# A change to a kernel

A Trainium2 kernel in raw Bass. Each change is traced through the code before it is run; then its result is given, and at the end why.

## The inputs

From the reference program:

~~~python
D_MODEL = 2048
BATCH = 1
SEQ = 256
DEPTH = 1
CHUNK = 64
Q_BLOCK = 128
N_MIXERS = 3
RMS_EPS = 1e-6
SB_HEADS = 16
SB_HEAD_DIM = D_MODEL // SB_HEADS
HG_HEADS = 16
HG_KEY_DIM = D_MODEL // HG_HEADS
HG_VAL_DIM = D_MODEL // HG_HEADS
HG_WIDTH = HG_HEADS * HG_KEY_DIM
MLA_HEADS = 16
MLA_NOPE = 128
MLA_ROPE = 64
MLA_V = 128
MLA_Q_RANK = 768
MLA_KV_RANK = 512
ROPE_THETA = 10000.0
D_FF = 4 * D_MODEL
MIX_WIDTH = D_MODEL
POOL_WIDTH = MIX_WIDTH // 2
POOL_WINDOWS = (2, 4, 8, 16)
POOL_GROUPS = len(POOL_WINDOWS)
POOL_GROUP_DIM = POOL_WIDTH // POOL_GROUPS
NSA_HEADS = 16
NSA_HEAD_DIM = (MIX_WIDTH - POOL_WIDTH) // NSA_HEADS
NSA_KV_GROUPS = 4
NSA_Q_PER_KV = NSA_HEADS // NSA_KV_GROUPS
KV_WIDTH = NSA_KV_GROUPS * NSA_HEAD_DIM
N_BRANCH = 3
CMP_BLOCK = 32
CMP_STRIDE = 16
CMP_HIDDEN = 256
SEL_BLOCK = 64
N_SEL = 8
WINDOW = 512
FORCE_SCORE = 1e4
IN_SPLITS = (POOL_WIDTH, NSA_HEADS * NSA_HEAD_DIM) + (KV_WIDTH,) * 6 + (NSA_HEADS * N_BRANCH,)
REL_BUCKETS = 32
def setup_inputs(seed=0):
    out = dict(first_inputs(seed))
    for name, value in second_inputs(seed + 1).items():
        if name != "x":
            out[name + "_2"] = value
    return out
def setup_inputs(seed=0):
    import zlib
    import numpy as np
    out = dict(_drawn_inputs(seed))
    spreads = {}
    factors = {'mix_norm_w_2': 2.977,
     'q_norm_w_2': 8.0,
     'k_norm_w_2': 8.0,
     'cmp_k_pos_2': 5.661,
     'cmp_k_b1_2': 35.467,
     'cmp_v_b1_2': 64.0,
     'pool_scale_2': 8.637,
     'ffn_norm_w_2': 16.879,
     'ple_norm_w_2': 64.0,
     'rel_bias_2': 2.975,
     'cmp_v_pos_2': 8.0}
    for name, (base, spread) in spreads.items():
        noise = np.random.default_rng([zlib.crc32(name.encode()), seed]).standard_normal(out[name].shape)
        drawn = base * np.exp(spread * noise) if base else spread * noise
        out[name] = __import__('jax').numpy.asarray(drawn.astype(out[name].dtype))
    for name, factor in factors.items():
        out[name] = (out[name] * factor).astype(out[name].dtype)
    return out
~~~

## The kernel

This version passes the check below. Parts that the changes do not touch are left out, as marked.

~~~python
from contextlib import ExitStack
import numpy as np
import concourse.bass as bass
from concourse import mybir
P = 128
F32 = mybir.dt.float32
U32 = mybir.dt.uint32
ALU = mybir.AluOpType
ACT = mybir.ActivationFunctionType
AX_X = mybir.AxisListType.X
S = 256
D = 2048
# ... lines 13 to 22 left out
G, R, DK = 4, 4, 64
CMP_L, CMP_S, CMP_H = 32, 16, 256
NCMP = S // CMP_S - CMP_L // CMP_S + 1
# ... lines 26 to 36 left out
def sums_of(jobs):
    return sum(2 if j in WIDE else 1 for j in jobs)
# ... lines 39 to 52 left out
X = {}
_n = 0
for _name, _count in _uses:
    X[_name] = _n
    _n += _count
def landed(j, q, d=0):
    return 16 * (j + 1 + (j >= J_CMP)) + 16 * d
def used(j, d=0):
    return 4 + 8 * (j + 1) + 8 * d
def win_width(n):
    return WIN_REST if WIN_BLOCKS[n] == 7 else 512
def pool_use(g):
    return X["pool"] + g - 1 if g else X["pool0"]
# ... lines 66 to 76 stand in the diff
    tri = (k >= q).astype(np.float32)
    ones = np.ones((P, P), np.float32)
    flip = (k + q == P - 1).astype(np.float32)
    strict = np.where(k < q, 0.0, NEG).astype(np.float32)
    neg = np.concatenate([strict, np.zeros((P, P), np.float32), strict], axis=1)
    iota = np.broadcast_to(np.arange(TOPK, dtype=np.float32), (P, TOPK))
    cst = np.concatenate([ident, tri, ones, flip, neg, iota], axis=1)
    band = np.zeros((S, 4, S), np.float32)
    for g, w in enumerate((2, 4, 8, 16)):
        for t in range(S):
            lo = max(t + 1 - w, 0)
            band[lo:t + 1, g, t] = np.float32(1.0) / np.float32(t + 1 - lo)
            band[t, g, t] -= 1.0
# ... lines 90 to 102 left out
def build(nc, a, out, line_dram):
    with ExitStack() as ctx:
        def sem(name):
            return ctx.enter_context(nc.semaphore(name))
# ... lines 107 to 124 left out
        big, big_at = place("big", 16384)
# ... lines 126 to 144 left out
        qnw = place("qnw", DK)[0]
        knw = place("knw", DK)[0]
# ... lines 147 to 150 left out
        nrm = place("nrm", 3 * 64)[0]
# ... lines 152 to 176 left out
        H_ = (v3(hTh, 0, 32, S), v3(hTl, 0, 32, S))
        qT, kT, V = v3(big, 0, 4, S), v3(big, 1024, 4, S), v3(big, 2048, MT, 512)
        tri_r, ones_r = sums_r[:, 0:P], sums_r[:, P:2 * P]
        sph, spl = v3(sps, 0, 4, TRI_W), v3(sps, 4 * TRI_W, 4, TRI_W)
        sphf = v3(sps[:, :].bitcast(F32), 0, 4, TRI_W)
        zm, ee, sp, at = (v3(big, 3072 + n * 1536, 4, TRI_W) for n in range(4))
        O_ = (v3(hTl, 1024, KC, S), v3(tmp_r, 0, KC, S))
        hTlf = hTl[:, :].bitcast(F32)
        U = v3(big, 0, MT, POOL_W)
        qn = big[:, 2048:4096].rearrange("p (m j r l d) -> p m j r l d", m=MT, j=2, r=R, l=2)
        qn3 = v3(big, 2048, MT * 16, DK)
        qTa = v3(big, 4096, 8, S)
        kvc = v3(big, 6144, MT, 1024)
# ... lines 190 to 196 stand in the diff
        Vcm = v3(big, 3584, G, DK)
        kcB = v3(big, 3840, 2, 2 * CPAD)
        kc2 = v3(big, 3968, 2, DK)
        flat = [tmp[:, v * 1024:(v + 1) * 1024].rearrange("p (l g c) -> p l g c", l=16, g=G) for v in range(2)]
        hid_rows = gbc[:, 1536:1792]
        mixT = v3(gbc, 0, 8, S)
        csc = big[:, 0:512].rearrange("p (l q r j c) -> p l q r j c", l=2, q=MT, r=R, j=2)
        csc3 = v3(big, 0, 32, CPAD)
        cex3 = v3(big, 512, 32, CPAD)
        Pc = big[:, 1024:2048].rearrange("p (q r g c) -> p q r g c", q=MT, r=R, g=G)
        Pc3 = v3(big, 1024, 8, P)
        sA = [v3(tmp, n * 512, 2, S) for n in range(4)]
        pA = [v3(tmp, 2048 + n * 512, 4, P) for n in range(2)] + [v3(big, 2048 + n * 512, 4, P) for n in range(2)]
        ob = v3(big, 0, MT, POOL_W)
        ot = v3(big, 3072, 8, DK)
# ... lines 212 to 234 left out
        bs = nrm[:, 0:12]
# ... lines 236 to 266 left out
        aux_evac = [sem(f"aux_evac{b}") for b in range(4)]
# ... lines 268 to 292 left out
        dve_link = sem("dve_link")
# ... lines 294 to 311 left out
        lg_done = sem("lg_done")
        s_ready = sem("s_ready")
        e_ready = sem("e_ready")
# ... lines 315 to 318 left out
        pv_done = sem("pv_done")
        o_added = sem("o_added")
# ... lines 321 to 350 left out
        def wait_aux_free(pe, k, more=0):
            if k >= 4:
                pe.wait_ge(aux_evac[k % 4], k // 4 + more)
        def wait_aux_evac(eng, k, more=0):
            eng.wait_ge(aux_evac[k % 4], k // 4 + 1 + more)
        def wait_acc_evac(eng, n, more=0):
            eng.wait_ge(acc_evac[n % 2], 2 * (n // 2) + 4 + more)
        block = ctx.enter_context(nc.Block())
        @block.sync
        def _(sp):
# ... lines 361 to 364 left out
            def job(j, w, n0, k0=0, width=512, d=0):
                rows = w.rearrange("(c p) n -> p c n", p=P)
                for q in range(4):
                    unit(j, q, v3(raw, q * 2048, 4, 512)[:, :, 0:width],
                         rows[:, k0 + 4 * q:k0 + 4 * q + 4, bass.ds(n0, width)], d=d)
            def wide_load(j, w, n0):
                rows = w.rearrange("(c p) n -> p c n", p=P)
                for q in range(4):
                    unit(j, q, v3(raw, q * 2048, 8, 256),
                         rows[:, 8 * (q % 2):8 * (q % 2) + 8, bass.ds(n0 + q // 2 * 256, 256)])
            rows = a["sb_w_qkv"].rearrange("(c p) n -> p c n", p=P)
            for n in range(NT):
                cols = slice(n * 512, n * 512 + 512)
                sp.dma_start(xr[:, :, cols], a["x"].rearrange("(m p) d -> p m d", p=P)[:, :, cols]).then_inc(x_landed[n], 16)
                unit(J_QKV, n, v3(raw, n * 2048, 4, 512), rows[:, 4 * n:4 * n + 4, 0:512])
# ... lines 380 to 391 left out
            for n in range(8):
                job(J_WIN + n, a["w_in"], WIN_BLOCKS[n] * 512, width=win_width(n))
                if n == 0:
                    for v, name in enumerate(("cmp_k_w2", "cmp_v_w2")):
                        sp.dma_start(v3(cst, P + v * P, 2, DK), a[name].rearrange("(h p) d -> p h d", p=P)
# ... lines 397 to 411 left out
            for q in range(4):
                rows = a[("cmp_k_w1", "cmp_v_w1")[q % 2]].rearrange("(l d) n -> d l n", d=DK)
                for half in range(2):
                    l0 = 16 * half + 8 * (q // 2)
                    unit(J_CMP, q, v3(raw, q * 2048, 8, CMP_H)[half * DK:(half + 1) * DK], rows[:, l0:l0 + 8, :], half == 0)
# ... lines 417 to 419 left out
            rows = a["w_out"].rearrange("(c p) n -> p c n", p=P)
            for t in range(4):
                for q in range(4):
                    n, k0 = 2 * (t % 2) + q // 2, 8 * (t // 2) + 4 * (q % 2)
                    unit(J_WOUT + t, q, v3(raw, q * 2048, 4, 512), rows[:, k0:k0 + 4, n * 512:n * 512 + 512])
# ... lines 425 to 434 left out
            rows = a["ple_w_gate"].rearrange("(c p) n -> p c n", p=P)
            for b in range(EG):
                sp.wait_ge(u_landed[GROUPS - 1][b], 16 * MT * per)
            for q in range(4):
                if q % 2 == 0:
                    sp.wait_ge(v_done[q // 2], MT * per * EG + EG)
                unit(J_GATE, q, v3(raw, q * 2048, 4, 512), rows[:, 4 * q:4 * q + 4, 0:512])
            for n in range(1, 4):
                job(J_GATE + n, a["ple_w_gate"], n * 512)
            for n in range(NT):
                for m in range(MT):
                    parts = 2 if n == NT - 1 and m == MT - 1 else 1
                    for h in range(parts):
                        cols = slice(n * 512 + h * 256, n * 512 + h * 256 + 512 // parts)
# ... lines 449 to 451 left out
        @block.scalar
        def _(act):
            links = [0]
            def link(ins):
                links[0] += 1
                ins.then_inc(act_link, 1)
                act.wait_ge(act_link, links[0])
# ... lines 459 to 466 left out
            for v, name in enumerate(("cmp_k", "cmp_v")):
                act.dma_start(tmp[88 + 2 * v:90 + 2 * v, 0:P], a[name + "_b1"].rearrange("(h p) -> h p", p=P)
                              ).then_inc(gain_landed, 16)
                for half in range(2):
                    act.dma_start(tmp[92 + 16 * v:108 + 16 * v, half * DK:(half + 1) * DK],
                                  a[name + "_pos"][16 * half:16 * half + 16, :]).then_inc(gain_landed, 16)
            act.dma_start(cst[:, P:], a["cst"][:, P:]).then_inc(cst_landed, 16)
            def squares(src, cols, sums, junk):
                for m in range(MT):
                    nc.scalar.activation(junk[m], src[:, m, cols], ACT.Square, accum_out=sums(m)).then_inc(sq_done, 1)
            def tile_squares(n, dst, junk=None):
                cols = slice(n * 512, n * 512 + 512)
# ... lines 479 to 516 left out
            act.dma_start(qnw[:, :], a["q_norm_w"].rearrange("(o d) -> o d", o=1).broadcast_to((P, DK))
                          ).then_inc(small_landed, 16)
            act.dma_start(knw[:, :], a["k_norm_w"].rearrange("(o d) -> o d", o=1).broadcast_to((P, DK))
# ... lines 520 to 596 left out
            def take_queries(u0):
                for u in range(u0, u0 + 2):
                    k = X["qt"] + u
                    act.wait_ge(aux_done, k + 1)
                    nc.scalar.copy(qTa[:, 2 * u:2 * u + 2, :], aux(k)[:, :].rearrange("p (c s) -> p c s", c=2)
                                   ).then_inc(aux_evac[k % 4], 1)
            def head_roots(n, at_, heads):
                act.wait_ge(head_ms, n + 1)
                nc.scalar.activation(nrm[:, at_ + 64:at_ + 64 + heads], nrm[:, at_:at_ + heads], ACT.Sqrt
                                     ).then_inc(head_rt, 1)
            for n in range(8):
# ... lines 608 to 617 left out
                if n < 7:
                    for hq in range(4):
                        conv(J_WIN + n + 1, hq, width=win_width(n + 1))
                        if n == 6 and hq == 0:
# ... lines 622 to 627 left out
                            opened.then_inc(aux_evac[k % 4], 1)
# ... lines 629 to 637 left out
                else:
                    for m in range(MT):
                        if blk < 2:
                            scaled_copy(U[:, m, blk * 512:blk * 512 + 512], ps[m][:, :], m).then_inc(acc_evac[n % 2], 1)
                        elif blk < 4:
                            for l in range(2):
                                q_raw = scaled_copy(qn[:, m, blk - 2, :, l, :], ps[m][:, l * 256:l * 256 + 256].rearrange(
                                    "p (r d) -> p r d", r=R), m)
# ... lines 646 to 654 left out
            nc.scalar.activation(nrm[:, 188:189], cst[:, 0:1], ACT.Gelu)
            act.wait_ge(pads_ready, 2)
            for h in range(2):
                k = X["hidt"] + h
                act.wait_ge(aux_done, k + 1)
                for v in range(2):
                    g1 = nc.scalar.activation(hc[:, v, h, :].rearrange("p (g c) -> p g c", g=G)[:, :, 0:CPAD],
                                              aux(k)[:, v * DK:(v + 1) * DK].rearrange("p (g c) -> p g c", g=G), ACT.Gelu,
                                              bias=b1c[:, 2 * v + h:2 * v + h + 1])
                g1.then_inc(aux_evac[k % 4], 1)
# ... lines 665 to 667 left out
                act.wait_ge(aux_done, k + 1)
                for c in range(2 * g, 2 * g + 2):
                    nc.scalar.activation(Ah_v[:, c, :], aux(k)[:, (c % 2) * S:(c % 2 + 1) * S], ACT.Copy,
                                         scale=psc[:, c:c + 1]).then_inc(a_hi, 1)
            pool_hi(0)
            act.wait_ge(cmp_shift, 1)
            nc.scalar.activation(cex3, cex3, ACT.Exp).then_inc(cmp_exp, 1)
            pool_hi(1)
            pool_hi(2)
            pool_hi(3)
            def wout_conv(w):
                conv(J_WOUT + w // 8, w % 8)
            def exps(u):
# ... lines 681 to 687 stand in the diff
                                         accum_out=nrm[:, sums:sums + 1]).then_inc(e_ready, 1)
            def take_turned(u):
                n = 2 * (att_unit(u)[1] + 1)
                act.wait_ge(turned, turn_use(u) + 1)
                if u >= 4:
                    act.wait_ge(pv_done, u - 3)
                nc.scalar.copy(pA[u % 4][:, 0:n, :], banks[4 + turn_use(u) % 2][:, 0:n * P].rearrange(
                    "p (n s) -> p n s", n=n)).then_inc(p_ready, 1)
            def out_hi(g):
                act.wait_ge(turned, out_turn_use(g) + 1)
                nc.scalar.copy(Ah_v[:, 8 + 2 * g:10 + 2 * g, :], banks[4 + out_turn_use(g) % 2][:, :].rearrange(
                    "p (c s) -> p c s", c=2)).then_inc(a_hi, 2)
            for w in range(4):
                wout_conv(w)
            act.wait_ge(co_done, 2)
            for n in range(2):
                nc.scalar.copy(ob[:, 0, n * 512:n * 512 + 512], banks[n][:, :]).then_inc(co_taken[0], 1)
            for s in range(40):
                if s < 32:
# ... lines 707 to 714 stand in the diff
            act.dma_start(gbc[:, :], a["ffn_norm_w"].rearrange("(o d) -> o d", o=1).broadcast_to((P, D))
                          ).then_inc(gbc_landed, 16)
            for n in range(NT):
                for w in range(20 + 4 * n, 24 + 4 * n):
                    if w < 32:
                        wout_conv(w)
                    else:
                        conv(J_WQ, w - 32)
                    if w in (25, 29):
                        take_tile("norm3", 3, n - 1)
                wait_acc_evac(act, A_WOUT + 8 + n)
                tile_squares(n, ss)
            def best_weights(block):
                act.wait_ge(best_shift, block + 1)
                m, h0, nh = blocks[block]
# ... lines 730 to 735 left out
            def take_scores(j, homes):
                for m in range(MT):
                    k = X["psc"] + 2 * j + m
                    act.wait_ge(aux_done, k + 1)
                    nc.scalar.copy(homes[m], aux(k)[:, :].rearrange("p (h k) -> p h k", h=4)).then_inc(aux_evac[k % 4], 1)
# ... lines 741 to 812 left out
            for n in range(NT):
# ... lines 814 to 823 left out
                for m in range(MT):
# ... lines 825 to 828 left out
                    if n == NT - 1 and m == MT - 1:
                        for h in range(2):
                            cols = slice(h * 256, h * 256 + 256)
# ... lines 832 to 836 left out
        @block.vector
        def _(dve):
            links = [0]
            def link(ins):
                links[0] += 1
                ins.then_inc(dve_link, 1)
                dve.wait_ge(dve_link, links[0])
            V_ = nc.vector
            def rms(n, squares):
# ... lines 846 to 849 left out
                link(V_.reciprocal(rstd[:, :], rt[:, :]))
# ... lines 851 to 863 left out
            def take_tile(name, gain, h0, n):
                for c in range(4 * n, 4 * n + 4):
# ... lines 866 to 871 left out
                    if c % 2:
                        lo.then_inc(aux_evac[k % 4], 1)
# ... lines 874 to 886 left out
            def add_tile(end, a_index, n):
                dve.wait_ge(parts_used, end)
                cols = slice(n * 512, n * 512 + 512)
# ... lines 890 to 892 left out
            def add_scaled_tile(end, a_index, n, scale):
                dve.wait_ge(parts_used, end)
                cols = slice(n * 512, n * 512 + 512)
# ... lines 896 to 898 left out
            def add_to_scaled_tile(end, a_index, n, scale):
                dve.wait_ge(parts_used, end)
                cols = slice(n * 512, n * 512 + 512)
# ... lines 902 to 908 left out
            V_.tensor_copy(gT[:, 0:16], aux(X["gain"])[:, 0:16]).then_inc(aux_evac[X["gain"] % 4], 1)
# ... lines 910 to 929 left out
            def log_weights(g):
                for h in range(4):
                    k = X["sb"] + 12 * g + 4 + h
                    dve.wait_ge(aux_done, k + 1)
                    V_.tensor_tensor(at[:, h, :], zm[:, h, :], aux(k)[:, 0:TRI_W], ALU.subtract
                                     ).then_inc(aux_evac[k % 4], 1)
            def take_outputs(g):
                for h in range(4):
                    k = X["sb"] + 12 * g + 8 + h
                    dve.wait_ge(o_hi, 4 * g + h + 1)
                    at_ = slice((4 * g + h) * S, (4 * g + h + 1) * S)
                    hi = slice(1024 + (4 * g + h) * S, 1024 + (4 * g + h + 1) * S)
                    V_.tensor_tensor(tmp_r[:, at_], aux(k)[:, 0:S], hTlf[:, hi], ALU.subtract).then_inc(aux_evac[k % 4], 1)
            def masked_logits(g):
                for h in range(4):
                    k = X["sb"] + 12 * g + h
                    dve.wait_ge(aux_done, k + 1)
                    V_.tensor_tensor(zm[:, h, :], aux(k)[:, 0:TRI_W], neg, ALU.add).then_inc(aux_evac[k % 4], 1)
            for g in range(SB_GROUPS):
# ... lines 949 to 951 left out
                rows = rbc[:, :].unsqueeze(1).broadcast_to((P, 2, S))
                def take_q(part):
                    add_halves(jq, part, big[:, 512 * part:512 * part + 512])
                    wait_acc_evac(dve, A_JOB[jq] + part)
                    V_.scalar_tensor_tensor(qT[:, 2 * part:2 * part + 2, :], qT[:, 2 * part:2 * part + 2, :], SB_SCALE, rows,
                                            ALU.mult, ALU.mult).then_inc(q_scaled, 1)
                def take_k(part):
                    add_halves(jq + 1, part, big[:, 1024 + 512 * part:1536 + 512 * part])
                    wait_acc_evac(dve, A_JOB[jq + 1] + part)
                    V_.tensor_tensor(kT[:, 2 * part:2 * part + 2, :], kT[:, 2 * part:2 * part + 2, :], rows, ALU.mult
# ... lines 962 to 970 left out
                else:
# ... lines 972 to 977 left out
                    for b in range(2):
                        V_.scalar_tensor_tensor(qT[:, 2 * b:2 * b + 2, :], banks[2 * (qa % 2) + b][:, :].rearrange(
                            "p (h s) -> p h s", h=2), SB_SCALE, rows, ALU.mult, ALU.mult).then_inc(acc_evac[qa % 2], 1)
# ... lines 981 to 1005 left out
            for half, (j1, j2, a1, a2) in enumerate(((J_W1, J_W2, A_W1, A_W2), (J_W1B, J_W2B, A_W1B, A_W2B))):
                for n in range(8):
# ... lines 1008 to 1018 left out
                    if half + n == 0:
# ... lines 1020 to 1022 left out
                        link(V_.reciprocal(rsq1[:, :], rsq1[:, :]))
                    dve.wait_ge(h_hi, 8 * half + n + 1)
                    cols = slice(n * 1024, n * 1024 + 1024)
                    V_.tensor_tensor(hTl[:, cols], h, hThf[:, cols], ALU.subtract).then_inc(h_ready, 1)
                for n in range(NT):
# ... lines 1028 to 1033 left out
                    if half:
# ... lines 1035 to 1037 left out
                        cols = slice(n * 512, n * 512 + 512)
                        for m in range(MT):
                            V_.tensor_tensor(xr[:, m, cols], xr[:, m, cols], gbc[:, cols], ALU.mult).then_inc(x2_ready, 1)
            def final_and_mix_norms():
# ... lines 1042 to 1045 left out
                link(V_.reciprocal(rfin[:, :], rt[:, :]))
# ... lines 1047 to 1052 left out
                link(V_.reciprocal(rmix[:, :], rt[:, :]))
# ... lines 1054 to 1056 left out
            def head_means(heads, at_, sq):
                link(V_.tensor_reduce(nrm[:, at_:at_ + heads], sq, AX_X, ALU.add))
                V_.tensor_scalar(nrm[:, at_:at_ + heads], nrm[:, at_:at_ + heads], 1.0 / DK, EPS, ALU.mult, ALU.add
                                 ).then_inc(head_ms, 1)
            def head_scale(t3, heads, at_, n):
                dve.wait_ge(head_rt, n + 1)
                link(V_.reciprocal(nrm[:, at_ + 128:at_ + 128 + heads], nrm[:, at_ + 64:at_ + 64 + heads]))
                r = nrm[:, at_ + 128:at_ + 128 + heads].unsqueeze(2)
                link(V_.tensor_tensor(t3, t3, r.broadcast_to((P, heads, DK)), ALU.mult))
            def flat_rows(v, pair):
                k = X["ct"] + 2 * v + pair
                dve.wait_ge(aux_done, k + 1)
                for half in range(2):
                    rows = slice(half * DK, (half + 1) * DK)
                    both = aux(k)[rows, :].rearrange("p (g s) -> p g s", g=2)[:, :, 16 * half:16 * half + 16 * NCMP]
                    for c in range(2):
                        last = V_.tensor_tensor(flat[v][rows, :, 2 * pair + c, 0:NCMP].rearrange("p l c -> p c l"),
                                                both[:, c, :].rearrange("p (c l) -> p c l", l=16),
                                                posT[v][rows, :].unsqueeze(1).broadcast_to((DK, NCMP, 16)), ALU.add)
                last.then_inc(aux_evac[k % 4], 1)
            qsq, ksq = v3(big, 0, 32, DK), v3(big, 0, 16, DK)
            for n in range(8):
                for hq in range(4, 8):
# ... lines 1080 to 1085 left out
                        head_squares(qn3, qsq)
                    if n == 2 and hq == 6:
                        head_means(32, 0, qsq)
                    if n == 3 and hq == 7:
                        for u in range(4):
                            flat_rows(u // 2, u % 2)
                    if n == 6 and hq == 4:
                        wait_acc_evac(dve, A_WIN + 3)
                        wait_acc_evac(dve, A_WIN + 4)
                        head_squares(kn3, ksq)
                    if n == 6 and hq == 5:
                        head_means(16, 32, ksq)
                    if n == 6 and hq == 7:
# ... lines 1099 to 1114 stand in the diff
                        V_.tensor_copy(gates[:, :], aux(k)[:, 0:MT * WIN_REST]).then_inc(aux_evac[k % 4], 1)
                if n < 7:
                    for hq in range(4):
                        conv(J_WIN + n + 1, hq, width=win_width(n + 1))
                        if n == 2 and hq == 0:
                            head_scale(qn3, 32, 0, 0)
                        if n == 2 and hq == 2:
                            V_.scalar_tensor_tensor(qn3, qn3, DK ** -0.5, qnw[:, :].unsqueeze(1).broadcast_to((P, 32, DK)),
                                                    ALU.mult, ALU.mult).then_inc(qk_norm, 1)
                if n == 0:
                    final_and_mix_norms()
                    dve.wait_ge(aux_done, X["line"] + 1)
                    V_.tensor_copy(gbc[0:16, 0:512], aux(X["line"])[0:16, :]).then_inc(aux_evac[X["line"] % 4], 1)
            def take_mixed(u):
                k = mixed_use(u)
                dve.wait_ge(aux_done, k + 1)
                V_.tensor_copy(mixT[:, 2 * u:2 * u + 2, :], aux(k)[:, :].rearrange("p (c s) -> p c s", c=2)
                               ).then_inc(aux_evac[k % 4], 1)
            def pool_lo(g):
# ... lines 1134 to 1139 left out
                lo.then_inc(aux_evac[k % 4], 1)
            for v in range(2):
                k = X["hid"] + v
                dve.wait_ge(aux_done, k + 1)
                V_.tensor_copy(hid_rows[v * DK:(v + 1) * DK, :], aux(k)[v * DK:(v + 1) * DK, 0:CMP_H]).then_inc(aux_evac[k % 4], 1)
# ... lines 1145 to 1149 left out
            for g in range(G):
                V_.tensor_copy(Vcm[32 * g:32 * g + NCMP, g, :], aux(k)[32 * g:32 * g + NCMP, DK:2 * DK])
            link(V_.tensor_copy(kc2[:, 0, :], aux(k)[:, 0:DK]))
# ... lines 1153 to 1155 left out
            link(V_.reciprocal(nrm[:, 176:177], nrm[:, 112:113]))
            link(V_.scalar_tensor_tensor(kc2[:, 0, :], kc2[:, 0, :], nrm[:, 176:177], knw[:, :], ALU.mult, ALU.mult))
            V_.tensor_copy(kc2[:, 1, :], kc2[:, 0, :]).then_inc(aux_evac[k % 4], 1)
# ... lines 1159 to 1165 left out
            V_.tensor_copy(kcB[0:DK, :, 0:CPAD], kc4[0:DK, :, 0, 0:CPAD])
            V_.tensor_copy(kcB[DK:P, :, CPAD:2 * CPAD], kc4[DK:P, :, 1, 0:CPAD]).then_inc(aux_evac[k % 4], 1)
# ... lines 1168 to 1171 left out
            pv = aux(k)[:, :].rearrange("p (q r j l c) -> p q r j l c", q=MT, r=R, j=2, l=2)
            for l in range(2):
                for q in range(MT):
                    off = 255 - P * q - (P - 1) + CMP_L - 1
                    for j in range(2):
                        bias = TB[:, (2 * j + l) * R:(2 * j + l) * R + R, off:off + CMP_S * (NCMP - 1) + 1:CMP_S]
                        last = V_.tensor_tensor(csc[:, l, q, :, j, 0:NCMP], pv[:, q, :, j, l, 0:NCMP], bias, ALU.add)
            last.then_inc(aux_evac[k % 4], 1)
            wait_aux_evac(dve, k)
            link(V_.tensor_reduce(nrm[:, 0:32], csc3, AX_X, ALU.max))
            mask = v3(big, 2048, 32, CPAD)
            V_.tensor_tensor(cex3, csc3, nrm[:, 0:32].unsqueeze(2).broadcast_to((P, 32, CPAD)), ALU.subtract
# ... lines 1184 to 1188 left out
            link(V_.tensor_reduce(nrm[:, 32:64], cex3, AX_X, ALU.add))
            link(V_.tensor_scalar(nrm[:, 32:64], nrm[:, 32:64], 1e-30, None, ALU.max))
            link(V_.reciprocal(nrm[:, 64:96], nrm[:, 32:64]))
            wait_aux_evac(dve, X["gr"])
            rc = nrm[:, 64:96].rearrange("p (l q r j) -> p l q r j", l=2, q=MT, r=R)
            gv = gates[:, :].rearrange("p (m j l r b) -> p m j l r b", m=MT, j=2, l=2, r=R)
# ... lines 1195 to 1200 left out
            cexv = cex3[:, :, :].rearrange("p (l q r j) c -> p l q r j c", l=2, q=MT, r=R)
            for l in range(2):
                for q in range(MT):
                    for j in range(2):
                        last = V_.tensor_tensor(Pc[:, q, :, 2 * j + l, 0:CPAD], cexv[:, l, q, :, j, :],
                                                rc[:, l, q, :, j].unsqueeze(2).broadcast_to((P, R, CPAD)), ALU.mult)
            last.then_inc(pc_ready, 1)
            pool_lo(1)
            for u in range(2):
                k = X["pct"] + u
                dve.wait_ge(aux_done, k + 1)
                V_.tensor_copy(PcT[:, 4 * u:4 * u + 4, :], aux(k)[:, :].rearrange("p (n s) -> p n s", n=4)
                               ).then_inc(aux_evac[k % 4], 1)
            pool_lo(2)
            pool_lo(3)
            def wout_conv(w):
                conv(J_WOUT + w // 8, w % 8)
            def logits(u):
                g, q, r, gq = att_unit(u)
                w = P * (q + 1)
                dve.wait_ge(lg_done, u + 1)
                if u >= 4:
                    dve.wait_ge(turned, turn_use(u - 4) + 1)
                for b in range(2):
                    last = V_.tensor_tensor_reduce(
                        out=sA[u % 4][:, b, 0:w], in0=banks[6 + u % 2][:, b * S:b * S + w], in1=TB[:, 4 * g + r, S - w:S],
                        scale=-1.0, scalar=3e38, op0=ALU.add, op1=ALU.min,
# ... lines 1228 to 1242 stand in the diff
                for b in range(2):
                    last = V_.tensor_tensor(cols, cols, ot[:, 4 * b:4 * b + 4, :].rearrange("p r d -> p (r d)"), ALU.add)
                    if b == 0:
                        link(last)
                last.then_inc(o_added, 1)
            def out_lo(g):
                dve.wait_ge(a_hi, H_MIX + 8 + 2 * g + 2)
                V_.tensor_tensor(Al_v[:, 8 + 2 * g:10 + 2 * g, :], banks[4 + out_turn_use(g) % 2][:, :].rearrange(
                    "p (c s) -> p c s", c=2), Ahf[:, 8 + 2 * g:10 + 2 * g, :], ALU.subtract).then_inc(o_split, 1)
            wout_conv(0)
            for s in range(40):
                if s < 32:
                    logits(s)
                if s % 8 == 7 and s < 32:
                    n = s // 8
                    add_to_scaled_tile(used(J_WOUT - 1) + 4 * (n + 1), A_WOUT + 2 * n, n, rfin)
                if s < 3:
                    wout_conv(s + 1)
                if s == 1:
                    dve.wait_ge(co_done, 4)
# ... lines 1263 to 1272 stand in the diff
                for w in range(20 + 4 * n, 24 + 4 * n):
                    if w < 32:
                        wout_conv(w)
                    else:
                        conv(J_WQ, w - 32)
                    if w in (25, 29):
                        take_tile("norm3", 3, H_NORM3, n - 1)
                add_tile(used(J_WOUT - 1) + 16 + 4 * (n + 1), A_WOUT + 8 + n, n)
            def best_keys(m, f0, src, work):
                fs = range(4)
                for f in fs:
                    last = V_.max(topv[m][:, f0 + f, 0:8], src[:, f, :])
# ... lines 1285 to 1296 left out
            def pair_sums(block, cand):
                m, h0, nh = blocks[block]
# ... lines 1299 to 1309 left out
            def first_pairs(block, cand, candw):
                nh = blocks[block][2]
# ... lines 1312 to 1316 left out
            def second_pairs(block, candw):
                nh = blocks[block][2]
# ... lines 1319 to 1324 left out
            def pair_keys(block, part, op, arg, res, oh):
                nh = blocks[block][2]
# ... lines 1327 to 1338 left out
            def expert_numbers(block):
                m, h0, nh = blocks[block]
# ... lines 1341 to 1347 left out
            def expert_weights(block):
                m, h0, nh = blocks[block]
                dve.wait_ge(best_exp, block + 1)
                link(V_.tensor_reduce(bs[:, HH:HH + nh], bv[:, 0:nh], AX_X, ALU.add))
                link(V_.reciprocal(bs[:, 2 * HH:2 * HH + nh], bs[:, HH:HH + nh]))
# ... lines 1353 to 1359 left out
            for u in range(4):
                k = X["skt"] + u
                dve.wait_ge(aux_done, k + 1)
                V_.tensor_copy(skT[:, 4 * u:4 * u + 4, :], aux(k)[:, :].rearrange("p (n s) -> p n s", n=4)
                               ).then_inc(aux_evac[k % 4], 1)
# ... lines 1365 to 1389 left out
            def route(step):
                block, piece = step // 8 + 1, step % 8
                m, h0, nh = blocks[block]
                work, cand, candw, oh = late
                scores = scr[0] if block == 3 else scr[1 + m]
                if block == 1:
# ... lines 1396 to 1401 left out
                if piece == 2:
                    pair_sums(block, cand)
                elif piece == 3:
                    first_pairs(block, cand, candw)
                elif piece == 4:
                    second_pairs(block, candw)
                elif piece == 5:
                    pair_keys(block, 0, ALU.logical_shift_right, 4, i1, oh)
                elif piece == 6:
                    pair_keys(block, 1, ALU.bitwise_and, 15, i2, oh)
                    expert_numbers(block)
                elif piece == 7:
                    expert_weights(block)
# ... lines 1415 to 1441 left out
            def sums_out(m):
                dve.wait_ge(v_done[GROUPS - 1], EG * (m + 1) * per + EG)
                for n in range(NT):
                    cols = slice(n * 512, n * 512 + 512)
# ... lines 1446 to 1454 left out
            def final_factor(m):
                dve.wait_ge(rt_ready, 5 + m)
                V_.reciprocal(r4[:, m:m + 1], rt[:, m:m + 1]).then_inc(r4_ready, 1)
# ... lines 1458 to 1521 left out
            for n in range(NT):
# ... lines 1523 to 1528 left out
                for m in range(MT):
                    if n == NT - 1 and m == MT - 1:
                        for h in range(2):
                            dve.wait_ge(last_gates, h + 1)
                            s = sg[n % 2][m][:, h * 256:h * 256 + 256]
                            cols = slice(n * 512 + h * 256, n * 512 + h * 256 + 256)
# ... lines 1535 to 1539 left out
                    cols = slice(n * 512, n * 512 + 512)
                    link(V_.tensor_tensor(s, s, pp[m][:, cols], ALU.mult))
                    V_.tensor_tensor(xf[m][:, cols], xf[m][:, cols], s, ALU.add).then_inc(out_ready, 1)
        @block.tensor
        def _(pe):
            def acc_free(n, more):
                pe.wait_ge(acc_evac[n % 2], 2 * (n // 2) + 2 + more)
            def rows_job(j, n, x=None, width=512, first=True, last=True, k0=0, jd=0, am=0,
# ... lines 1548 to 1551 left out
                for hq in range(8):
# ... lines 1553 to 1556 left out
                    for c in range(2):
                        kc = k0 + 2 * hq + c
                        for m in range(MT):
                            o = banks[2 * (n % 2) + m][:, 0:width]
                            ms_ = slice(m * P, (m + 1) * P)
# ... lines 1562 to 1567 left out
            def cols_job(j, n, jd=0, am=0, before=None):
                acc_free(n, am)
                xh, xl = A_
                for hq in range(8):
# ... lines 1572 to 1575 left out
                    for c in range(2):
                        kc = 2 * hq + c
                        for b in range(4):
                            o = banks[2 * (n % 2) + b // 2][:, (b % 2) * S:(b % 2 + 1) * S]
                            bs_ = slice(b * P, (b + 1) * P)
# ... lines 1581 to 1587 left out
            def wide_job(j, n, before=None):
                for hq in range(8):
# ... lines 1590 to 1595 left out
                    for c in range(4):
                        kc = 4 * s + c
                        for b in range(2):
                            o = banks[2 * ((n + part) % 2) + b]
                            bs_ = slice(b * P, (b + 1) * P)
# ... lines 1601 to 1791 left out
            for l in range(16):
                for v in range(2):
# ... lines 1794 to 1796 left out
                    mm = nc.tensor.matmul(aux(X["hid"] + v)[v * DK:(v + 1) * DK, 0:CMP_H],
# ... lines 1798 to 1806 left out
            w2c = [v3(cst, P + v * P, 2, DK) for v in range(2)]
# ... lines 1808 to 1830 left out
            for v in range(2):
                for h in range(2):
                    mm = nc.tensor.matmul(aux(k)[:, v * DK:(v + 1) * DK], hc[:, v, h, :], w2c[v][:, h, :],
# ... lines 1834 to 1854 left out
            for n in range(MT * R * 2):
                q, r, j = n // (2 * R), n // 2 % R, n % 2
                mm = nc.tensor.matmul(aux(k)[:, n * 2 * CPAD:(n + 1) * 2 * CPAD], qTa[:, 4 * j + r, q * P:(q + 1) * P],
                                      kcB[:, j, :], start=True, stop=True)
            mm.then_inc(aux_done, 1)
            wait_aux_evac(pe, X["mixed2"] + 1)
            for g in range(1, 4):
                pooled(g)
            pe.wait_ge(aux_done, pool_use(3) + 1)
            pe.sem_inc(parts_used, 8)
            pe.wait_ge(pc_ready, 1)
            for q in range(MT):
                k = X["pct"] + q
                wait_aux_free(pe, k)
                turn(k, [(r * P, Pc3[:, 4 * q + r, :]) for r in range(R)])
# ... lines 1870 to 1880 stand in the diff
                    out4 = banks[2 * q + n][:, :].rearrange("p (g r d) -> p g r d", g=2, r=R)
                    for r in range(R):
                        mm = nc.tensor.matmul(out4[:, :, r, :], PcT[:, R * q + r, :], Vcm[:, 2 * n:2 * n + 2, :],
                                              start=True, stop=True)
# ... lines 1885 to 1890 stand in the diff
                    return
                for g in range(4):
                    if out_turn_use(g) == t - 2:
                        pe.wait_ge(o_split, g + 1)
                        return
                for u in range(32):
                    if turn_use(u) == t - 2:
                        pe.wait_ge(p_ready, u + 1)
            def att_turn(u):
                q = att_unit(u)[1]
                t = turn_use(u)
                pe.wait_ge(e_ready, 2 * (u + 1))
                turn_bank_free(t)
                for b in range(2):
                    for k in range(q + 1):
                        n = b * (q + 1) + k
                        mm = nc.tensor.transpose(banks[4 + t % 2][:, n * P:(n + 1) * P], sA[u % 4][:, b, k * P:(k + 1) * P],
                                                 ident)
# ... lines 1909 to 1915 stand in the diff
                        n = 2 * c + m
                        mm = nc.tensor.transpose(banks[4 + t % 2][:, n * P:(n + 1) * P],
                                                 ob[:, m, (2 * g + c) * P:(2 * g + c + 1) * P], flip)
                mm.then_inc(turned, 1)
            def att_values(u):
                g, q, r, gq = att_unit(u)
                pe.wait_ge(p_ready, u + 1)
                if r == 0 and gq < 2:
                    pe.wait_ge(co_taken[1], gq + 1)
                elif r == 0:
                    pe.wait_ge(o_added, gq - 1)
                for b in range(2):
                    o = banks[2 + gq % 2][:, b * S + r * DK:b * S + (r + 1) * DK]
                    for k in range(q + 1):
                        mm = nc.tensor.matmul(o, pA[u % 4][:, b * (q + 1) + k, :], vn[:, b, k, g * DK:(g + 1) * DK],
                                              start=k == 0, stop=k == q)
                mm.then_inc(pv_done, 1)
            def wout_part(w, blocks_=(0, 1)):
                j, hq, s = J_WOUT + w // 8, w % 8, w % 4
                half, n = w // 16, w // 4 % 4
                a_index = A_WOUT + (2 * n if half == 0 else 8 + n)
                if s == 0 and 0 in blocks_:
                    acc_free(a_index, 0)
                    if w == 0:
                        pe.wait_ge(co_taken[0], 2)
                if half:
                    pe.wait_ge(o_split, s + 1)
                pe.wait_ge(split_done, 8 * j + hq + 9)
                for c in blocks_:
                    kc = 8 * half + 2 * s + c
                    for m in range(MT):
                        o = banks[2 * (a_index % 2) + m][:, :]
                        ms_ = slice(m * P, (m + 1) * P)
                        nc.tensor.matmul(o, Ah_v[:, kc, ms_], whv[s][:, c, :], start=s == 0 and c == 0, stop=False)
                        nc.tensor.matmul(o, Ah_v[:, kc, ms_], wlv[s][:, c, :], start=False, stop=False)
                        mm = nc.tensor.matmul(o, Al_v[:, kc, ms_], whv[s][:, c, :], start=False, stop=s == 3 and c == 1)
# ... lines 1952 to 1973 stand in the diff
                if w in (22, 26):
                    n = (w - 22) // 4
                    wait_acc_evac(pe, A_WOUT + 8 + n)
                    turn_tile("norm3", n)
                wout_part(w)
            def key_scores(j):
                wait_acc_evac(pe, A_WQ + j)
                for m in range(MT):
                    k = X["psc"] + 2 * j + m
                    wait_aux_free(pe, k)
                    for f in range(4):
                        mm = nc.tensor.matmul(aux(k)[:, f * P:(f + 1) * P], qp[j % 2][:, f, m * P:(m + 1) * P],
                                              skT[:, 4 * j + f, :], start=True, stop=True)
# ... lines 1987 to 2064 left out
            def gate_part(n, hq, m):
                for c in range(2):
                    kc, s = 2 * hq + c, hq % 4
                    o = banks[2 * ((A_GATE + n) % 2) + m][:, :]
                    ms_ = slice(m * P, (m + 1) * P)
# ... lines 2070 to 2100 left out
        @block.gpsimd
# ... lines 2102 to 2216 left out
~~~

## The check

Each version is built for the chip and then run in the instruction-level simulator with its race detector on. The run must end, and the outputs must be finite and agree with the reference within bounds. A version can fail by a data race, a semaphore race, a deadlock, NaN or inf, wrong values, a read of memory that it has not written, or a refusal by the build. The simulator fills memory that was never written with NaN and refuses most reads of bytes that still belong to an earlier tile. The race detector takes semaphore waits and drains, with what follows from them, as order. Queue order serves between TensorE's matmuls and transposes, except in the row-tile case below; on another engine it does not order a compute instruction's write after an earlier compute instruction's read, whatever the distance. It also counts as data races, when nothing orders them, two engines on one PSUM bank and 32-partition quadrant, reads included; two matmuls from different row tiles of one tiling mode into one bank and quadrant; and two Pool instructions in which different Q7 cores both read or both write the same 16 partitions, the cores being counted from each operand's start partition. A wait on an engine's compute instruction covers its earlier compute instructions. Most reads of SBUF or PSUM bytes last written under another tensor's name are refused, padding included.

## Change 1, to the kernel above

~~~diff
--- before.py
+++ after.py
@@ -66,11 +66,13 @@
 def mixed_use(u):
     return X[f"mixed{u}"] if u < 2 else X["mixed2"] + u - 2
 def att_unit(u):
-    return u // 8, u // 4 % 2, u % 4, u // 4
+    block = u // 8
+    return 2 * (block // 2) + u % 2, block % 2, u % 8 // 2, 2 * block + u % 2
+OUT_STEPS = (20, 21, 36, 37)
 def turn_use(u):
-    return u + max(0, (u - 4) // 8)
+    return u + sum(s < u + 2 for s in OUT_STEPS)
 def out_turn_use(g):
-    return turn_use(min(8 * g + 11, 31)) + 1
+    return min(OUT_STEPS[g] - 2, 31) + 1 + g
 def host_constants():
     k, q = np.arange(P)[:, None], np.arange(P)[None, :]
     ident = (k == q).astype(np.float32)
@@ -190,7 +192,7 @@
         kn = big[:, 7168:8192].rearrange("p (b m c) -> p b m c", b=2, m=MT)
         kn3 = v3(big, 7168, 16, DK)
         vn = big[:, 8192:9216].rearrange("p (b m c) -> p b m c", b=2, m=MT)
-        kz = [big[:, o:o + 1024].rearrange("p (b j s) -> p b j s", b=2, j=2) for o in (9216, 6144)]
+        kk = big[:, 6144:7168].rearrange("p (b j s) -> p b j s", b=2, j=2)
         TB = v3(big, 10240, 16, TRI_W)
         gw = big[0:WIN_REST, 1536:1792]
         hc = big[:, 3072:3584].rearrange("p (v h c) -> p v h c", v=2, h=2)
@@ -681,7 +683,7 @@
                 g, q, r, gq = att_unit(u)
                 act.wait_ge(s_ready, u + 1)
                 for b in range(2):
-                    sums = 8 + 8 * (gq % 2) + 4 * b + r
+                    sums = 8 + 8 * (gq % 4) + 4 * b + r
                     nrm_max = 2 * (u % 4) + b
                     nc.scalar.activation(sA[u % 4][:, b, 0:P * (q + 1)], sA[u % 4][:, b, 0:P * (q + 1)], ACT.Exp,
                                          scale=-1.0, bias=nrm[:, nrm_max:nrm_max + 1],
@@ -707,8 +709,8 @@
                     exps(s)
                 if 2 <= s < 34:
                     take_turned(s - 2)
-                if s >= 13 and (s - 13) % 8 == 0:
-                    out_hi((s - 13) // 8)
+                if s in OUT_STEPS:
+                    out_hi(OUT_STEPS.index(s))
                 if s >= 3 and s % 2 and s < 35:
                     wout_conv(4 + (s - 3) // 2)
             act.wait_ge(o_split, 4)
@@ -1099,16 +1101,12 @@
                         head_scale(kn3, 16, 32, 1)
                         V_.tensor_tensor(kn3, kn3, knw[:, :].unsqueeze(1).broadcast_to((P, 16, DK)), ALU.mult
                                          ).then_inc(qk_norm, 1)
-                    if n == 5 and hq == 6:
-                        V_.memset(big[0:DK, 6144:7168], 0.0)
                     if n == 7 and hq == 6:
-                        V_.memset(big[DK:P, 9216:10240], 0.0)
                         for u in range(2):
                             k = X["kt"] + u
                             dve.wait_ge(aux_done, k + 1)
                             both = aux(k)[:, :].rearrange("p (j s) -> p j s", j=2)
-                            V_.tensor_copy(kz[0][0:DK, u, :, :], both[0:DK])
-                            V_.tensor_copy(kz[1][DK:P, u, :, :], both[DK:P]).then_inc(aux_evac[k % 4], 1)
+                            V_.tensor_copy(kk[:, u, :, :], both).then_inc(aux_evac[k % 4], 1)
                     if n == 7 and hq == 7:
                         k = X["gr"]
                         dve.wait_ge(aux_done, k + 1)
@@ -1228,15 +1226,16 @@
                         accum_out=nrm[:, 2 * (u % 4) + b:2 * (u % 4) + b + 1])
                 last.then_inc(s_ready, 1)
             def group_out(gq):
-                g, q = gq // 2, gq % 2
-                c = nrm[:, 24 + 8 * (gq % 2):32 + 8 * (gq % 2)]
-                dve.wait_ge(e_ready, 8 * (gq + 1))
-                link(V_.reciprocal(c, nrm[:, 8 + 8 * (gq % 2):16 + 8 * (gq % 2)]))
+                last_unit = 8 * (gq // 2) + 6 + gq % 2
+                g, q = att_unit(last_unit)[0:2]
+                c = nrm[:, 40 + 8 * (gq % 4):48 + 8 * (gq % 4)]
+                dve.wait_ge(e_ready, 2 * (last_unit + 1))
+                link(V_.reciprocal(c, nrm[:, 8 + 8 * (gq % 4):16 + 8 * (gq % 4)]))
                 g0 = q * WIN_REST + 12 * g
                 gate = gates[:, g0:g0 + 12].rearrange("p (r t) -> p t r", t=3)[:, 1:3, :]
                 c2 = c.rearrange("p (b r) -> p b r", b=2)
                 link(V_.tensor_tensor(c2, c2, gate, ALU.mult))
-                dve.wait_ge(pv_done, 4 * gq + 4)
+                dve.wait_ge(pv_done, last_unit + 1)
                 link(V_.tensor_tensor(ot, banks[2 + gq % 2][:, :].rearrange("p (n d) -> p n d", n=8),
                                       c.unsqueeze(2).broadcast_to((P, 8, DK)), ALU.mult))
                 cols = ob[:, q, 256 * g:256 * g + 256]
@@ -1263,10 +1262,10 @@
                     for n in range(2):
                         V_.tensor_copy(ob[:, 1, n * 512:n * 512 + 512], banks[2 + n][:, :]).then_inc(co_taken[1], 1)
                     dve.wait_ge(co_taken[0], 2)
-                if s >= 7 and (s - 7) % 4 == 0 and s < 36:
-                    group_out((s - 7) // 4)
-                if s >= 14 and (s - 14) % 8 == 0:
-                    out_lo((s - 14) // 8)
+                if 10 <= s < 36 and (s - 10) % 8 < 2:
+                    group_out(2 * ((s - 10) // 8) + (s - 10) % 8)
+                if s - 1 in OUT_STEPS:
+                    out_lo(OUT_STEPS.index(s - 1))
                 if s >= 3 and s % 2 and s < 35:
                     wout_conv(4 + (s - 3) // 2)
             for n in range(NT):
@@ -1870,11 +1869,10 @@
             def att_logits(u):
                 g, q, r, gq = att_unit(u)
                 w = P * (q + 1)
-                if u >= 2:
-                    pe.wait_ge(s_ready, u - 1)
+                rows = slice(g % 2 * DK, (g % 2 + 1) * DK)
                 both = banks[6 + u % 2][:, :].rearrange("p (b s) -> p b s", b=2)
-                nc.tensor.matmul(both[:, :, 0:w], qTa[:, R * (g // 2) + r, q * P:(q + 1) * P],
-                                 kz[g % 2][:, :, g // 2, 0:w], start=True, stop=True).then_inc(lg_done, 1)
+                nc.tensor.matmul(both[:, :, 0:w], qTa[rows, R * (g // 2) + r, q * P:(q + 1) * P],
+                                 kk[rows, :, g // 2, 0:w], start=True, stop=True).then_inc(lg_done, 1)
             for q in range(MT):
                 wait_aux_evac(pe, X["pct"] + q)
                 for n in range(2):
@@ -1885,6 +1883,7 @@
                     mm.then_inc(co_done, 1)
             for u in range(2):
                 wait_aux_evac(pe, pool_use(2 + u))
+            for u in range(2):
                 att_logits(u)
             def turn_bank_free(t):
                 if t < 2:
@@ -1909,7 +1908,7 @@
                 mm.then_inc(turned, 1)
             def out_turn(g):
                 t = out_turn_use(g)
-                pe.wait_ge(o_added, 2 * g + 2)
+                pe.wait_ge(o_added, 4 * (g // 2) + 3 + g % 2)
                 turn_bank_free(t)
                 for c in range(2):
                     for m in range(MT):
@@ -1952,22 +1951,26 @@
                 if 1 in blocks_:
                     mm.then_inc(parts_used, 1)
             for s in range(40):
-                if 2 <= s < 32:
+                if 2 <= s < 32 and s % 2 == 0:
+                    pe.wait_ge(s_ready, s)
                     att_logits(s)
+                    att_logits(s + 1)
                 if 2 <= s < 34:
                     att_turn(s - 2)
-                if s == 37:
-                    wout_part(16)
-                    wout_part(17)
-                if s >= 13 and (s - 13) % 8 == 0:
-                    out_turn((s - 13) // 8)
-                if 3 <= s < 35:
+                if s in (36, 37):
+                    wout_part(s - 20)
+                if s in OUT_STEPS:
+                    out_turn(OUT_STEPS.index(s))
+                values_last = s % 8 in (3, 4)
+                if 3 <= s < 35 and not values_last:
                     att_values(s - 3)
                 if s < 32 and s % 8 == 0:
                     wout_part(s // 2)
                 elif s < 32 and s % 8 < 7:
                     half_part = s % 8 + 1
                     wout_part(s // 8 * 4 + half_part // 2, (half_part % 2,))
+                if 3 <= s < 35 and values_last:
+                    att_values(s - 3)
             pe.wait_ge(o_added, 8)
             pe.sem_inc(acc_evac[1], 8)
             for w in range(18, 32):
~~~

### Trace

**1. The hunks, in order.**
- Index helpers: `att_unit` interleaves two KV groups. `OUT_STEPS`, `turn_use` and `out_turn_use` renumber banks 4/5 and the `turned` values.
- Views: the two `kz` views become one `kk` at big 6144..7168.
- ACT `exps`: sums move to nrm 8..39. `out_hi` runs at steps 20, 21, 36, 37.
- DVE window loop: both memsets go, and one copy per `kt` tile fills `kk`.
- DVE `group_out`: new nrm slots 40..71 and new `e_ready` and `pv_done` values. It runs at s=10, 11, 18, 19, 26, 27, 34, 35. `out_lo` runs one step after each `out_hi`.
- PE `att_logits`: 64-row operands, issued in pairs after one `s_ready` wait into banks 6 and 7.
- PE setup and `out_turn`: the two evacuation waits precede both first logits, and the `o_added` value changes.
- PE loop: parts 16/17 run at s=36/37, and values move after the part when s%8 is 3 or 4.

**2. Units.** u=0 gives (g0,q0,r0,gq0), u=1 gives (1,0,0,1), u=6 gives (0,0,3,0), u=8 gives (0,1,0,2), u=17 gives (3,0,0,5), and u=31 gives (3,1,3,7). Every (g,q,r) occurs once. The last unit of gq is 8*(gq//2)+6+gq%2: 6, 7, 14, 15, 22, 23, 30, 31, each with r=3.

**3. Turn numbering.** PE order at s=20 is att_turn(18), out_turn(0). `turn_use(18)`=18 because 20<20 is false, and `out_turn_use(0)`=18+1+0=19. At s=21, turn_use(19)=20 and out_turn_use(1)=19+1+1=21. u=20 gives 22 and u=31 gives 33. out 2 is 31+1+2=34 and out 3 is 35. The numbers run 0..35 in issue order with no gap, so each `turned` wait names its own increment.

**4. Do the two 64-row matmuls collide?** `rows = slice(g % 2 * DK, ...)` puts odd g on row tile 64. Since g%2 equals u%2, bank 6 (`banks[6 + u % 2]`) only receives row tile 0 and bank 7 only receives row tile 64. The pair never shares a bank. Earlier full-height writes to these aux banks are followed by both `wait_aux_evac(pe, pool_use(2 + u))` waits. Completion order across the two tiles matters for `lg_done`: could unit s+1's increment meet the wait for unit s? The Trainium skill's page "TensorE: Matmul & The Clock Gate" says packed matmuls start and end in program order, so the count stays ordered.

**5. Are the operands legal and equal in value?** Stationary is qTa[64 rows, 128 columns], and moving is kk[64 rows, 2, w] with 2w ≤ 512. Both start at the same partition, 0 or 64, which are row positions the same page allows. The output spans 128 partitions and lies in one bank. `qn` has inner order (j r l d), so chunk 4j+r holds l=g%2 on rows 64l..64l+63. The old odd view supplied zeros on the other half, so dropping those rows leaves the product unchanged. The copy `kk[:, u, :, :]` writes all 128 partitions, so no byte depends on a removed memset.

**6. Is big[0:64, 6144:7168] free when `kk` is written?** It overlaps `kvc` block m=0. The `ct` tiles built for the compression paths are consumed by `flat_rows` at n=3, hq=7, after `aux_done`. The copy comes at n=7, later than the removed n=5 memset of the same bytes, and rows 64..127 were already written at n=7. The `ct` turning lines are left out. The first logits read follows the `kt` evacuations, which come before the awaited pool evacuations on DVE.

**7. Logit bank reuse.** At s=2 PE waits `s_ready` ≥ 2, so logits 0 and 1 have read banks 6 and 7. At s=20 it waits 20, covering units 18 and 19. s=30 waits 30. DVE `logits(s)` needs only the pair of that step. Writing sA[u%4] and the maxima in nrm 0..7 waits for turn u-4, which itself waited on `e_ready`, so ACT's in-place pass and bias read are finished.

**8. nrm slots.** Sums are 8+8*(gq%4)+4b+r, at most 39, and reciprocals are 40..71. The two sets are disjoint. exps(8) uses slot 24 while group 0's sums at 8..15 await s=10. Slot 8 is rewritten by exps(16), which waits `s_ready` 17. DVE increments that after the linked reciprocal of group_out(0). Group 2 is read at s=18 and overwritten by exps(24), after `s_ready` 25. Could reciprocals at 64..71 overwrite `rc` too early? The last `rc` read increments `pc_ready`, PE waits for it before the pct turns, and DVE waits on those turns' `aux_done`. That wait orders the later write.

**9. `group_out` waits.** gq0 waits e_ready 14 and pv_done 7, gq2 waits 30 and 15, and gq7 waits 64 and 32. `e_ready` rises twice per unit and `pv_done` once, so the values match. Gate and ob indices for gq2 come from unit 14, giving g=0, q=1. Reuse of `ot` is covered by the linked reciprocal at the start of the next call.

**10. PSUM 2/3.** Unit 0 waits co_taken[1] ≥ 1 and unit 1 waits ≥ 2, matching the copy order of banks 2 and 3. Unit 8 waits o_added 1 (group 0 drained bank 2), unit 9 waits 2, and unit 25 (gq7) waits 6, which covers group 5, the previous user of bank 3. Accumulation over k finishes before the next start in the bank, so interleaving breaks no sum.

**11. Does a loop of waits arise at s=11?** PE att_values(8) needs group_out(0) from DVE s=10. That needs lg_done 11 (PE s=10), turn 6 (PE s=8) and values 6 (PE s=9). ACT reaches p_ready 7 at s=8. All are earlier. At s=12, o_added 2 needs values 7 from PE s=10.

**12. Out steps.** out_turn(0) reads gq 0 and 2, so o_added 3 is right. g=1 needs 4, g=2 needs 7 and g=3 needs 8, as the formula gives. At PE s=21, out_turn(1) with t=21 waits o_split 1. DVE s=21 runs logits(21), whose lg_done 22 came at PE s=20, then out_lo(0), fed by ACT s=20. At PE s=23, t=23 waits o_split 2 from DVE s=22, whose logits were issued at PE s=22. At s=36, t=34 waits p_ready 31, and at s=37, t=35 waits p_ready 32. Both come from ACT by s=33. The last `out_lo` is at s=38, inside range(40).

**13. Output parts.** wout_part(16) at s=36 needs o_split 1 and its conversion from s=27, and part 17 needs o_split 2 and s=29. Conversion 12 at s=19 needs part 8, finished at PE s=16, and conversion 19 at s=33 needs part 15 from s=30. Part order is unchanged, so the `parts_used` ends still fit. Moving values after the part at s%8 of 3 and 4 only delays a wait.

**14. Weighing.** No fault follows from the printed lines. The riskiest new access is the pair of 64-row matmuls. `banks[6 + u % 2]` together with g%2 = u%2 separates their banks, and `pe.wait_ge(s_ready, s)` protects the readers. Residual risk lies in how the detector treats `lg_done` across row tiles, and in left-out users of big 6144 or nrm. The forecast is a pass.

Verdict before the run: it passes the check (chance of passing: 85 in 100).

### Result

The version passed the check. It also gave the right result on a Trainium2 chip.

## Why change 1 passed

A near version failed with a data race:

~~~text
RaceCondition: Single-core race (core 0)
WRITE(big_57) without proper synchronization with prior op READ(big_57) which is PE instruction #7050, but this WRITE is only synchronized with PE instructions through #7032.
Prior Instruction I-14501 :  PE Matmult out=[dt.float32@bank4_set+128:[[512, 128], [1, 128]]] in=[dt.float32@cst_64_set+384:[[912, 128], [1, 128]], dt.float32@big_57_set+1536:[[16384, 128], [1, 128]]] start_tensor_calc=True stop_tensor_calc=True is_transpose=True tile_size=(128, 128) tile_position=(0, 0) 
[cut]
~~~

From that version to this one:

~~~diff
--- before.py
+++ after.py
@@ -1909,5 +1909,5 @@
             def out_turn(g):
                 t = out_turn_use(g)
-                pe.wait_ge(o_added, 2 * g + 2)
+                pe.wait_ge(o_added, 4 * (g // 2) + 3 + g % 2)
                 turn_bank_free(t)
                 for c in range(2):
~~~

The place most easily broken is `out_turn(g)`, which reads `ob` for both `m`. Under the new `att_unit` the q=1 half of g=0 is gq 2 and that of g=2 is gq 6. `group_out` runs in gq order with one `o_added` increment each, so the needed counts are 3, 4, 7, 8. `4 * (g // 2) + 3 + g % 2` gives exactly these.

The near version's `2 * g + 2` gives 2, 4, 6, 8: one short at g=0 and g=2. The message's read, `big_57_set+1536` into `bank4_set+128`, is `ob` m=1, column 512: g=2, c=0, m=1, use 34. The unordered write is likely `group_out(6)`'s addition at s=34, since the message does not name its line. The last `s_ready` wait on PE is at s=30, and the `e_ready` wait at s=33 reaches DVE only as far as logits 31 at s=31, so neither covers a write at s=34.

At g=0 the short count is covered: `pe.wait_ge(s_ready, s)` at s=20 needs logits 19, which DVE issues after `group_out(2)`. In the kernel before the change, groups 2g and 2g+1 were the two halves of g, so `2 * g + 2` was enough.

The deciding rule comes from the code's count, and the message confirms it. The row-tiled logits hold because g%2 equals u%2, so `banks[6 + u % 2]` gives each row tile its own bank.

The trace in hindsight. The forecast was right. Step 12 decided it: out_turn(0) reads gq 0 and 2, and it matched counts 3, 4, 7, 8 to the formula. Step 4 closed the bank question for the row tiles. Step 6 rested partly on the left-out `ct` turning lines, and step 13 on left-out conversion waits and `parts_used` ends. The pass settles step 14's doubt over the checker's view of `lg_done` across row tiles, and its doubt over unseen users of big 6144 and nrm.

To carry over. When a change reorders the units that feed a counting semaphore, recompute for each consumer which increment covers the last producer of every slice it reads. Check the final consumers separately, because waits elsewhere in the loop may cover a short count only in earlier steps.
